# FFN norm weight replicated by TensorE into the PSUM region of the normalised rows, in place of the per-tile SBUF loads

A Trainium2 kernel in raw Bass, reviewed for correctness before it was run.

## The reference

~~~python
import math
import jax
import jax.numpy as jnp
from jax import lax
import numpy as np
D_MODEL = 1024
BATCH = 1
SEQ = 1024
DEPTH = 1
DEC_BATCH = 8
DEC_SEQ = 4
PAST_LEN = 4096
PAGE_SIZE = 128
MIX_WIDTH = D_MODEL
ATTN_HEADS = 8
ATTN_KV_HEADS = 2
HEAD_DIM = 64
GQA_GROUP = ATTN_HEADS // ATTN_KV_HEADS
ATTN_WIDTH = ATTN_HEADS * HEAD_DIM
KV_WIDTH = ATTN_KV_HEADS * HEAD_DIM
WINDOW = 128
ATTN_BLOCK = WINDOW
ATTN_SCALE = HEAD_DIM ** -0.5
REL_BUCKETS = 32
REL_MAX_DIST = WINDOW
HG_WIDTH = MIX_WIDTH - ATTN_WIDTH
HG_HEADS = 4
HG_DK = HG_WIDTH // HG_HEADS
HG_DV = HG_WIDTH // HG_HEADS
HG_CHUNK = 64
PEER_HEADS = 8
PEER_NKEYS = 128
PEER_EXPERTS = PEER_NKEYS * PEER_NKEYS
PEER_DKEY = 256
PEER_HALF = PEER_DKEY // 2
PEER_TOPK = 16
PEER_BLOCK = 128
EPS = 1e-6
IN_WIDTH = ATTN_WIDTH + 2 * KV_WIDTH + 4 * HG_WIDTH
SPLITS = [ATTN_WIDTH, ATTN_WIDTH + KV_WIDTH, ATTN_WIDTH + 2 * KV_WIDTH,
          ATTN_WIDTH + 2 * KV_WIDTH + HG_WIDTH, ATTN_WIDTH + 2 * KV_WIDTH + 2 * HG_WIDTH,
          ATTN_WIDTH + 2 * KV_WIDTH + 3 * HG_WIDTH]
F32 = jnp.float32
kernel_name = 'hymba_swa_hgrn2_peer_step'
def rmsnorm(x, w):
    xf = x.astype(F32)
    y = xf * lax.rsqrt(jnp.mean(xf * xf, axis=-1, keepdims=True) + EPS)
    return (y * w.astype(F32)).astype(x.dtype)
def t5_bucket(dist):
    n = jnp.maximum(dist, 0)
    max_exact = REL_BUCKETS // 2
    nf = jnp.maximum(n, 1).astype(F32)
    large = max_exact + (jnp.log(nf / max_exact) / math.log(REL_MAX_DIST / max_exact)
                         * (REL_BUCKETS - max_exact)).astype(jnp.int32)
    large = jnp.minimum(large, REL_BUCKETS - 1)
    return jnp.where(n < max_exact, n, large)
def rel_bias(dist, table):
    q_len, k_len = dist.shape
    b = table.astype(F32)[t5_bucket(dist)]
    return jnp.transpose(b, (2, 0, 1)).reshape(ATTN_KV_HEADS, GQA_GROUP, q_len, k_len)
def sink_softmax(s, mask, sinks):
    sink = sinks.astype(F32).reshape(ATTN_KV_HEADS, GQA_GROUP, 1, 1)
    s = jnp.where(mask, s, -jnp.inf)
    m = jnp.maximum(jnp.max(s, axis=-1, keepdims=True), sink)
    p = jnp.exp(s - m)
    return p / (jnp.sum(p, axis=-1, keepdims=True) + jnp.exp(sink - m))
def swa_prompt(q, k, v, sinks, rel_table):
    bsz, seq = q.shape[:2]
    nb = seq // ATTN_BLOCK
    qb = q.reshape(bsz, nb, ATTN_BLOCK, ATTN_KV_HEADS, GQA_GROUP, HEAD_DIM)
    kb = k.reshape(bsz, nb, ATTN_BLOCK, ATTN_KV_HEADS, HEAD_DIM)
    vb = v.reshape(bsz, nb, ATTN_BLOCK, ATTN_KV_HEADS, HEAD_DIM)
    pad = ((0, 0), (1, 0), (0, 0), (0, 0), (0, 0))
    kk = jnp.concatenate([jnp.pad(kb[:, :-1], pad), kb], axis=2)
    vv = jnp.concatenate([jnp.pad(vb[:, :-1], pad), vb], axis=2)
    s = jnp.einsum('bnqhgd,bnkhd->bnhgqk', qb, kk).astype(F32) * ATTN_SCALE
    dist = (jnp.arange(ATTN_BLOCK)[:, None] + ATTN_BLOCK) - jnp.arange(2 * ATTN_BLOCK)[None, :]
    kpos = jnp.arange(nb)[:, None] * ATTN_BLOCK - ATTN_BLOCK + jnp.arange(2 * ATTN_BLOCK)[None, :]
    mask = ((dist >= 0) & (dist <= WINDOW))[None] & (kpos >= 0)[:, None, :]
    p = sink_softmax(s + rel_bias(dist, rel_table), mask[:, None, None], sinks)
    o = jnp.einsum('bnhgqk,bnkhd->bnqhgd', p, vv.astype(F32))
    return o.reshape(bsz, seq, ATTN_WIDTH)
def swa_sample(q, k, v, k_buf, v_buf, sinks, rel_table):
    bsz, t = q.shape[:2]
    wb = k_buf.shape[1]
    kk = jnp.concatenate([k_buf.astype(k.dtype), k], axis=1)
    vv = jnp.concatenate([v_buf.astype(v.dtype), v], axis=1)
    qg = q.reshape(bsz, t, ATTN_KV_HEADS, GQA_GROUP, HEAD_DIM)
    s = jnp.einsum('bqhgd,bkhd->bhgqk', qg, kk).astype(F32) * ATTN_SCALE
    dist = (wb + jnp.arange(t))[:, None] - jnp.arange(wb + t)[None, :]
    mask = (dist >= 0) & (dist <= WINDOW)
    p = sink_softmax(s + rel_bias(dist, rel_table), mask, sinks)
    o = jnp.einsum('bhgqk,bkhd->bqhgd', p, vv.astype(F32)).reshape(bsz, t, ATTN_WIDTH)
    return o, kk[:, t:], vv[:, t:]
def hgrn2_chunked(q, k, logf, v, s0, chunk):
    bsz, t = q.shape[:2]
    n = t // chunk
    def split(a):
        a = a.reshape(bsz, n, chunk, HG_HEADS, a.shape[-1])
        return jnp.transpose(a, (1, 0, 3, 2, 4))
    idx = jnp.arange(chunk)
    causal = (idx[:, None] >= idx[None, :])[:, :, None]
    def step(state, inp):
        qc, kc, gc, vc = inp
        b = jnp.cumsum(gc, axis=-2)
        dec = jnp.exp(jnp.where(causal, b[:, :, :, None, :] - b[:, :, None, :, :], -jnp.inf))
        a = jnp.einsum('bhtk,bhtsk,bhsk->bhts', qc, dec, kc)
        o = jnp.einsum('bhts,bhsv->bhtv', a, vc) + jnp.einsum('bhtk,bhkv->bhtv', qc * jnp.exp(b), state)
        b_last = b[:, :, -1:, :]
        state = jnp.exp(b_last[:, :, 0, :])[..., None] * state + jnp.einsum(
            'bhsk,bhsv->bhkv', kc * jnp.exp(b_last - b), vc)
        return state, o
    s_new, o = lax.scan(step, s0, (split(q), split(k), split(logf), split(v)))
    o = jnp.transpose(o, (1, 0, 3, 2, 4)).reshape(bsz, t, HG_HEADS, HG_DV)
    return o, s_new
def peer(x2d, w_q, sub_keys, u, v):
    n_tok, d = x2d.shape
    nblk = -(-n_tok // PEER_BLOCK)
    xp = jnp.pad(x2d, ((0, nblk * PEER_BLOCK - n_tok), (0, 0))).reshape(nblk, PEER_BLOCK, d)
    keys = sub_keys.astype(F32)
    def blk(xb):
        qry = (xb @ w_q).astype(F32).reshape(PEER_BLOCK, PEER_HEADS, 2, PEER_HALF)
        sc = jnp.einsum('thcd,hcnd->thcn', qry, keys)
        sv, si = lax.top_k(sc, PEER_TOPK)
        cand = sv[:, :, 0, :, None] + sv[:, :, 1, None, :]
        cidx = si[:, :, 0, :, None] * PEER_NKEYS + si[:, :, 1, None, :]
        fv, fi = lax.top_k(cand.reshape(PEER_BLOCK, PEER_HEADS, PEER_TOPK * PEER_TOPK), PEER_TOPK)
        eidx = jnp.take_along_axis(cidx.reshape(PEER_BLOCK, PEER_HEADS, PEER_TOPK * PEER_TOPK), fi, axis=-1)
        gate = jax.nn.softmax(fv, axis=-1)
        ue = u[eidx]
        ve = v[eidx]
        act = jax.nn.gelu(jnp.einsum('thkd,td->thk', ue, xb).astype(F32), approximate=False)
        return jnp.einsum('thk,thkd->td', (gate * act).astype(xb.dtype), ve)
    y = lax.map(blk, xp).reshape(nblk * PEER_BLOCK, d)
    return y[:n_tok]
def decoder_layer(x, cache, lb, norm_mix_w, w_in, sinks, rel_table, hg_norm_w, w_o,
                  norm_ffn_w, peer_w_q, peer_sub_keys, peer_u, peer_v):
    bsz, t, _ = x.shape
    xn = rmsnorm(x, norm_mix_w)
    proj = xn @ w_in
    q_a, k_a, v_a, q_h, f_h, i_h, g_h = jnp.split(proj, SPLITS, axis=-1)
    q_a = q_a.reshape(bsz, t, ATTN_HEADS, HEAD_DIM)
    k_a = k_a.reshape(bsz, t, ATTN_KV_HEADS, HEAD_DIM)
    v_a = v_a.reshape(bsz, t, ATTN_KV_HEADS, HEAD_DIM)
    if cache is None:
        attn = swa_prompt(q_a, k_a, v_a, sinks, rel_table)
        wb = min(WINDOW, t)
        k_new, v_new = k_a[:, t - wb:], v_a[:, t - wb:]
        s0 = jnp.zeros((bsz, HG_HEADS, HG_DK, HG_DV), F32)
    else:
        k_buf, v_buf, s_prev = cache
        attn, k_new, v_new = swa_sample(q_a, k_a, v_a, k_buf, v_buf, sinks, rel_table)
        s0 = s_prev.astype(F32)
    fgate = lb + (1.0 - lb) * jax.nn.sigmoid(f_h.astype(F32))
    heads = lambda a: a.reshape(bsz, t, HG_HEADS, -1)
    o_h, s_new = hgrn2_chunked(heads(jax.nn.silu(q_h.astype(F32))), heads(1.0 - fgate),
                               heads(jnp.log(fgate)), heads(i_h.astype(F32)), s0,
                               math.gcd(t, HG_CHUNK))
    o_h = o_h * lax.rsqrt(jnp.mean(o_h * o_h, axis=-1, keepdims=True) + EPS)
    o_h = o_h.reshape(bsz, t, HG_WIDTH) * hg_norm_w.astype(F32) * jax.nn.silu(g_h.astype(F32))
    mix = jnp.concatenate([attn.astype(x.dtype), o_h.astype(x.dtype)], axis=-1) @ w_o
    h = x + mix
    hn = rmsnorm(h, norm_ffn_w)
    y = h + peer(hn.reshape(bsz * t, D_MODEL), peer_w_q, peer_sub_keys, peer_u, peer_v).reshape(bsz, t, D_MODEL)
    return y, k_new.astype(x.dtype), v_new.astype(x.dtype), s_new.astype(x.dtype)
def setup_inputs(seed: int = 0) -> dict:
    key = jax.random.key(seed)
    ks = jax.random.split(key, 18)
    def nrm(k, shape, scale):
        return jax.random.normal(k, shape, F32) * scale
    win_buf = min(WINDOW, PAST_LEN)
    return {
        'x_prompt': nrm(ks[0], (BATCH, SEQ, D_MODEL), 1.0),
        'x_sample': nrm(ks[1], (DEC_BATCH, DEC_SEQ, D_MODEL), 1.0),
        'cache_k_win': nrm(ks[2], (DEPTH, DEC_BATCH, win_buf, ATTN_KV_HEADS, HEAD_DIM), 1.0),
        'cache_v_win': nrm(ks[3], (DEPTH, DEC_BATCH, win_buf, ATTN_KV_HEADS, HEAD_DIM), 1.0),
        'state_hgrn': nrm(ks[4], (DEPTH, DEC_BATCH, HG_HEADS, HG_DK, HG_DV), 0.5),
        'norm_mix_w': 1.0 + nrm(ks[5], (DEPTH, D_MODEL), 0.02),
        'w_in': nrm(ks[6], (DEPTH, D_MODEL, IN_WIDTH), D_MODEL ** -0.5),
        'attn_sinks': nrm(ks[7], (DEPTH, ATTN_HEADS), 0.5),
        'rel_bias_table': nrm(ks[8], (REL_BUCKETS, ATTN_HEADS), 0.5),
        'hg_lb': nrm(ks[9], (DEPTH + 1, HG_WIDTH), 0.1),
        'hg_norm_w': 1.0 + nrm(ks[10], (DEPTH, HG_WIDTH), 0.02),
        'w_o': nrm(ks[11], (DEPTH, MIX_WIDTH, D_MODEL), MIX_WIDTH ** -0.5),
        'norm_ffn_w': 1.0 + nrm(ks[12], (DEPTH, D_MODEL), 0.02),
        'peer_w_q': nrm(ks[13], (DEPTH, D_MODEL, PEER_HEADS * PEER_DKEY), D_MODEL ** -0.5),
        'peer_sub_keys': nrm(ks[14], (DEPTH, PEER_HEADS, 2, PEER_NKEYS, PEER_HALF), PEER_HALF ** -0.5),
        'peer_u': nrm(ks[15], (DEPTH, PEER_EXPERTS, D_MODEL), D_MODEL ** -0.5),
        'peer_v': nrm(ks[16], (DEPTH, PEER_EXPERTS, D_MODEL), 0.5),
        'norm_final_w': 1.0 + nrm(ks[17], (D_MODEL,), 0.02),
    }
def reference(x_prompt, x_sample, cache_k_win, cache_v_win, state_hgrn, norm_mix_w, w_in,
              attn_sinks, rel_bias_table, hg_lb, hg_norm_w, w_o, norm_ffn_w, peer_w_q,
              peer_sub_keys, peer_u, peer_v, norm_final_w):
    lower_bounds = jnp.cumsum(jax.nn.softmax(hg_lb.astype(F32), axis=0), axis=0)
    xp, xs = x_prompt, x_sample
    kp_l, vp_l, sp_l, ks_l, vs_l, ss_l = [], [], [], [], [], []
    for l in range(DEPTH):
        weights = (lower_bounds[l], norm_mix_w[l], w_in[l], attn_sinks[l], rel_bias_table, hg_norm_w[l],
                   w_o[l], norm_ffn_w[l], peer_w_q[l], peer_sub_keys[l], peer_u[l], peer_v[l])
        xp, kp, vp, sp = decoder_layer(xp, None, *weights)
        xs, ksm, vsm, ssm = decoder_layer(xs, (cache_k_win[l], cache_v_win[l], state_hgrn[l]), *weights)
        kp_l.append(kp)
        vp_l.append(vp)
        sp_l.append(sp)
        ks_l.append(ksm)
        vs_l.append(vsm)
        ss_l.append(ssm)
    y_prompt = rmsnorm(xp, norm_final_w)
    y_sample = rmsnorm(xs, norm_final_w)
    return (y_prompt, y_sample, jnp.stack(kp_l), jnp.stack(vp_l), jnp.stack(sp_l),
            jnp.stack(ks_l), jnp.stack(vs_l), jnp.stack(ss_l))
_drawn_inputs = setup_inputs
def setup_inputs(seed=0):
    import zlib
    import numpy as np
    out = dict(_drawn_inputs(seed))
    spreads = {}
    factors = {'attn_sinks': 25.521, 'norm_final_w': 8.105}
    for name, (base, spread) in spreads.items():
        noise = np.random.default_rng([zlib.crc32(name.encode()), seed]).standard_normal(out[name].shape)
        drawn = base * np.exp(spread * noise) if base else spread * noise
        out[name] = jnp.asarray(drawn.astype(out[name].dtype))
    for name, factor in factors.items():
        out[name] = (out[name] * factor).astype(out[name].dtype)
    return out
~~~

## The kernel before

This version passed the check below.

Parts that the change does not touch are left out, as marked.

~~~python
from contextlib import ExitStack
import numpy as np
import concourse.bass as bass
from concourse import mybir
F32 = mybir.dt.float32
I32 = mybir.dt.int32
U32 = mybir.dt.uint32
U8 = mybir.dt.uint8
BF16 = mybir.dt.bfloat16
ALU = mybir.AluOpType
ACT = mybir.ActivationFunctionType
AX = mybir.AxisListType
P = 128
D = 1024
DC = D // P
SEQ, DEC_B, DEC_T = 1024, 8, 4
NS = DEC_B * DEC_T
TILES = SEQ // P
TOK = SEQ + NS
HEADS, KV, DH = 8, 2, 64
GRP = HEADS // KV
SCALE = DH ** -0.5
HG = 4
BUCKETS, WINDOW = 32, 128
NEG = -1.0e30
CHUNKS = 22
C_Q, C_K, C_V, C_QH, C_F, C_I, C_G = 0, 4, 5, 6, 10, 14, 18
PH, TOPK = 8, 16
PICKS = PH * TOPK
WIDE, NARROW = 4, 4
FLAT = WIDE * TOPK
CANDS = FLAT + (TOPK - WIDE) * NARROW
LEVELS = [64, 32, 16, 8, 4, 2, 1]
NL = len(LEVELS) + 1
LOWEST = -3.0e38
EPS = 1e-6
RING = 15
U_SETS = {0: (0, 1, 2, 3, 12), 1: (8,), 4: (9, 10)}
V_SETS = {0: (4, 5, 6, 7, 14, 13), 4: (11,)}
V_LAG = 2
DIAGS = 3
ACTS = 16
SUM_LAG = 2
SIDE, SIDE_LAG = 2 * P, 3
SGRP = P // NS
S_OFF = (C_G + 4 - 1) * NS
S_NEXT = S_OFF + D + NS
# ... lines 48 to 50 left out
LATER = 2 * CHUNKS
BLOCK_AT = {-1: [96 + 2 * b for b in range(6)],
# ... lines 53 to 56 left out
FOLD_AT = [40 + 2 * c for c in range(2 * PH)]
EARLY = {5: (0, 1), 6: (2, 3, 4), 7: (5, 6, 7, 8), 8: (9, 10, 11, 12), 9: (13,), 10: (14, 15), 11: (16, 17), 12: (18,),
         13: (19,), 14: (20, 21, 22), 15: (23, 24), 16: (25, 26), 17: (27, 28, 29), 18: (30, 31), 19: (32, 33), 20: (34,), 21: (35, 36)}
FIRST_LEFT = 37
SKEW = 3 * P
ORDER = [0, 1, 2, 3, 4, TILES, 5, 6, 7]
TURN_AFTER = [1, 3, 5, 7, 9, 11, 13]
BIAS_AFTER = [1, 3]
SKIP_M = 14
STATE_AT = [0, 2, 4, 7, 9, 11, 14, 16]
MIX, TURN, SCALED, SUMMED, SQUARED, NORMED, NORM_TURN, NORM_KEPT = range(1000, 1008)
W_O, SCORE, KEPT, TOP, CAND, PLACES, CAND_TOP, SPLIT, ONE_HOT, GATE, PICK, GATED = range(1100, 2300, 100)
def late_times(mix, w_o, summed, score, kept, top, cand, cand_top, split, one_hot, gate, pick):
    t = {MIX: mix, TURN: mix + 1, SCALED: mix + 2, SUMMED: summed, SQUARED: summed + 1, NORM_TURN: summed + 1,
         NORM_KEPT: summed + 2, NORMED: summed + 3, CAND: cand, PLACES: cand + 1, SPLIT: split, GATE: gate, PICK: pick, GATED: pick + 1}
# ... lines 72 to 78 left out
TIMES_FIRST = {k: k for k in range(59)} | late_times(
    56, lambda c: 59 + c // 2, 67, lambda c: 72 + 3 * c // 4, lambda g: 78 + 6 * g, lambda g, x: 79 + 6 * g + x,
    99, lambda j: 100 + 2 * j, 108, 110, 104, 116)
TIMES_NEAR = {k: k for k in range(28)} | {20: 9, 29: 13, 30: 14} | {k: k - 10 for k in range(32, 56)} | late_times(
    46, lambda c: 49 + c // 2, 58, lambda c: 63 + 3 * c // 4, lambda g: 69 + 6 * g, lambda g, x: 70 + 6 * g + 2 * x,
    92, lambda j: 94 + 3 * j, 106, 107, 108, 113)
TIMES_FAR = {1: -34, 4: -22, 6: -19, 8: -16, 10: -9, 20: -7, 12: -6, 14: -4, 16: -3, 17: -2, 18: -1, 19: 0, 29: 1, 21: 2,
# ... lines 86 to 88 left out
TIMES_SAMPLE = {1: -24, 5: -22, 2: -18, 4: -15, 6: -13, 7: -12, 10: -11, 9: -10, 11: -8, 12: -6, 13: -4, 14: -2, 17: -1, 15: 0,
# ... lines 90 to 137 left out
U_SLOTS = ring_table(U_SETS)
V_SLOTS = ring_table(V_SETS)
# ... lines 140 to 147 left out
def build(nc, a):
    proj = nc.dram_tensor("proj", (TILES, P, CHUNKS, P), F32, kind="Internal").ap()
    skewed = nc.dram_tensor("skewed", (HEADS * P * SKEW,), F32, kind="Internal").ap()
    proj_s = nc.dram_tensor("proj_s", (P, CHUNKS, NS), F32, kind="Internal").ap()
    xn_dram = nc.dram_tensor("xn_dram", (P, DC * PASS3), F32, kind="Internal").ap()
    ctx = ExitStack()
    with ctx:
        def sb(name, shape, dt=F32):
            return ctx.enter_context(nc.sbuf_tensor(name, shape, dt))
        def sem(name):
            return ctx.enter_context(nc.semaphore(name))
# ... lines 159 to 178 left out
        ps = ctx.enter_context(nc.psum_tensor("ps", [P, 8, 512], F32))
        Y = [ps[:, 0, :], ps[:, 1, :]]
        F = [ps[:, 4 + n, :] for n in range(4)]
        hn_u = ps[:, 2:4, :].rearrange("p b x -> p (b x)")
        SCORE_BANK = (2, 3, 0, 1)
# ... lines 184 to 193 left out
        rmax, nmax, den, esink = vec(GRP), vec(HEADS), vec(HEADS), vec(HEADS)
        decay, ssq4 = vec(HG), vec(HG)
        ssq, rstd = vec(1), vec(1)
        ssq_y, rstd_y = vec(1), vec(1)
        gsum, iota16 = vec(PH), vec(TOPK)
        tsel, tab_rep, bsel = vec(DEC_T), vec(HEADS), vec(DEC_B)
        fold = vec(NS)
        staged_s = vec(NS)
        assert taken[0] <= 200
        names = """consts_in w_o_in w_q_in x_a0 x_a1 masks_in masks_kept a_root a_scaled a_turned a_kept w_a0 w_a1 w_a2 w_a3 w_b0 w_b1
            i_turned i_kept g_turned g_kept keys_in m_mm m_kept_a m_kept_v bias_mm bias_kept bias_out bias_in wp_done kept proj_out0 proj_out1 block kept_b proj_out proj_out_odd
            ident_in parked xn_in table_in
            x_in proj_in w_ffn_in w_fin_in kv_shifted turned kept_ig v_kept
            scores s_masked p_ready p_turned p_kept pv mix_attn
            hg_f hg_ln hg_k lev_d lev_e lev_q lev_mm lev_kept
            qe_exp qe_ready kd_d kd_exp kd_ready kd_turned kd_kept hg_out s_new rms_root mix_ready
            mix_turned mix_kept h_mm h_ready ssq_root rstd_ready h_turned h_t_kept hn_taken
            sc_mm sc_kept gate_d gate_exp topk_done
            sc_done y_taken y_root y_ready y_out
            dots diag_ready vsum side_sum idx_done own_dve own_act rows_written
            caches_in cache_out out_kv k7_turned k7_kept set_up lb_shifted lb_exp s_turned s_tab_ready s_bias_mm s_bias_kept
            st_in0 st_in1 st_in2 st_out0 st_out1 st_out2 kdm_ready st_mm st_new ot_kept ot_turned o_kept""".split()
        S = {n: sem(n) for n in names}
        row_in = [sem(f"row_in{n}") for n in range(RING)]
        ring = rows[:, :].rearrange("p (r d) -> p r d", d=D)
# ... lines 219 to 248 left out
        xn_3 = rows[:, 12 * D - DC * PASS3:12 * D]
        staged_odd = rows[:, 7 * D:7 * D + PASS3]
        staged_s_odd = rows[:, 7 * D + PASS3:7 * D + PASS2]
        wp = [rows[:, (12 + n) * D:(13 + n) * D].rearrange("p (c n) -> p c n", c=DC) for n in range(2)]
        wp_later = [bias[:, n * D:(n + 1) * D].rearrange("p (c n) -> p c n", c=DC) for n in range(2)]
        w_first = wp + [w_o[:, n, :].rearrange("p (c n) -> p c n", c=DC) for n in range(2)]
        xn_first = xn_3_first.rearrange("p (c t) -> p c t", c=DC)
        place_of = {0: (xn_1, 0), 1: (xn_1, P), 2: (xn_2, 0), 3: (xn_2, P), 4: (xn_2, 2 * P), TILES: (xn_2, 3 * P),
                    5: (xn_first, 0), 6: (xn_first, P), 7: (xn_first, 2 * P)}
        table = resid[1][0:BUCKETS + 1, :].rearrange("p (h q) -> p h q", h=HEADS)
        bucket_of = resid[0][0:BUCKETS + 1, 0:SKEW]
        replicated = [r2[:, 0:4 * SKEW], bias[:, 0:4 * SKEW]]
        w_ffn = [rows[:, 14 * D:15 * D] if f == 0 else r3[:, :] for f in range(TILES + 1)]
        w_fin = r2[:, D:2 * D]
        y_squares = [r2[:, D:2 * D] if w < TILES - 1 else r2[:, 0:D] for w in range(TILES + 1)]
        kc_t = bias[:, 0:D]
        vc = bias[:, D:2 * D].rearrange("p (b x) -> p b x", b=DEC_B)
        s_probs = r2[:, 0:D + NS]
        s_probs_t = [r2[:, D + NS + c * P:D + NS + (c + 1) * P] if c < 7 else
                     r1[:, S_NEXT + 652 + (c - 7) * P:S_NEXT + 652 + (c - 6) * P] for c in range(9)]
        s_mask = r1[:, S_OFF:S_NEXT]
        s_bias = r1[:, S_NEXT:S_NEXT + 264].rearrange("p (g j) -> p g j", g=KV)
        s_oh = r1[:, S_NEXT + 264:S_NEXT + 396]
        s_tab = r1[:, S_NEXT + 396:S_NEXT + 652]
        k7_out, k_s_out = staged[:, 0:P], staged[0:NS, P:2 * P]
# ... lines 274 to 286 left out
        def _(sp):
# ... lines 288 to 298 left out
            token_tile(0)
            sp.dma_start(ident[:, :], a["ident"]).then_inc(S["ident_in"], 16)
            sp.dma_start(w_mix, a["norm_mix_t"]).then_inc(S["ident_in"], 16)
            token_tile(1)
            sp.dma_start(masks, a["level_masks"]).then_inc(S["masks_in"], 16)
            for dst, src in ((mix_scale[:, 4:8], "hg_norm_t"), (lb_in, "hg_lb_t"), (sinks, "sinks"), (sinks_s, "sinks_s"),
                             (iota16, "iota16"), (tsel, "tsel"), (tab_rep, "table_rep"), (bsel, "bsel"), (fold, "fold")):
                sp.dma_start(dst, a[src]).then_inc(S["consts_in"], 16)
            sp.dma_start(w_ffn_t, a["norm_ffn"][0, :].rearrange("(c p) -> p c", p=P), allow_slow_non_contiguous=True).then_inc(S["consts_in"], 16)
            sp.dma_start(table[0:BUCKETS, :, :], a["table"]).then_inc(S["table_in"], 16)
            sp.dma_start(bucket_of, a["bucket_of"]).then_inc(S["table_in"], 16)
# ... lines 310 to 319 left out
            for part in (6, 7):
                cs = slice(2 * part, 2 * part + 2)
                sp.dma_start(w_sc[:, cs, :], w_q_t[:, cs, :]).then_inc(S["w_q_in"], 16)
            sp.wait_ge(S["a_kept"], 2 * (TILES + 1))
            sp.dma_start(xn_dram, xn_3_first).then_inc(S["parked"], 16)
            sp.wait_ge(S["masks_kept"], 1)
            sp.wait_ge(S["wp_done"], CHUNKS)
            sp.dma_start(w_o[:, :, :], a["w_o"].rearrange("(c p) n -> p c n", p=P)).then_inc(S["w_o_in"], 16)
            def finish(w):
                if w < TILES - 1:
                    sp.wait_ge(S["y_root"], w + 1)
                    sp.dma_start(w_fin, a["norm_final"]).then_inc(S["w_fin_in"], 16)
                sp.wait_ge(S["y_ready"], w + 1)
                sp.dma_start(a["y_sample"] if is_sample(w) else y_tiles[w], resid[w % 2][0:ntok(w), :]).then_inc(S["y_out"], 16)
            def load_w_ffn(f):
                sp.wait_ge(S["topk_done"], f + 1)
                sp.dma_start(w_ffn[f], a["norm_ffn"]).then_inc(S["w_ffn_in"], 16)
            def load_proj(f):
                sp.wait_ge(S["sc_done"], f)
                if f == 1:
                    for j in range(2):
                        sp.wait_ge(S[f"proj_out{j}"], 16 * (CHUNKS // 2))
                if f == 2:
                    sp.wait_ge(S["proj_out_odd"], stores_before(CHUNKS, True))
                    sp.wait_ge(S["proj_out"], stores_before(CHUNKS))
                if f == 5:
                    sp.wait_ge(S["proj_out"], stores_before(LATER))
                sp.dma_start(pj, proj[f, :, 0:CHUNKS - 1, :]).then_inc(S["proj_in"], 16)
                if f == 2:
                    load_w_ffn(f - 1)
                sp.wait_ge(S["kv_shifted"], f + 1)
                sp.dma_start(k_t[:, 1, :], proj[f, :, CHUNKS - 1, :]).then_inc(S["proj_in"], 16)
                if f >= 2 and f - 2 in BLOCK_AT:
                    sp.wait_ge(S["block"], blocks_before(f - 1, 0))
                    load_bias()
            def load_sample(f):
                sp.wait_ge(S["sc_done"], f)
                sp.wait_ge(S["s_new"], f)
                sp.dma_start(spj, proj_s[:, 0:CHUNKS - 1, :]).then_inc(S["proj_in"], 16)
                sp.dma_start(s_mask, a["s_mask"]).then_inc(S["caches_in"], 16)
                sp.dma_start(s_oh, a["s_onehot"]).then_inc(S["caches_in"], 16)
                sp.dma_start(a["v_win_prompt"], v_n[:, 1, :]).then_inc(S["out_kv"], 16)
                sp.dma_start(a["state_prompt"], state[:, :, :]).then_inc(S["out_kv"], 16)
                sp.wait_ge(S["k7_kept"], 1)
                sp.dma_start(k_t[:, 1, 0:NS], proj_s[:, CHUNKS - 1, :]).then_inc(S["proj_in"], 16)
                sp.dma_start(a["k_win_prompt"], k7_out).then_inc(S["out_kv"], 16)
            def load_caches():
# ... lines 367 to 371 left out
            def sample_caches(f):
                sp.wait_ge(S["v_kept"], f + 2)
                for b in range(DEC_B):
                    sp.dma_start(a["k_win_sample"][b, WINDOW - DEC_T:WINDOW, :],
# ... lines 376 to 395 left out
            for p in periods:
# ... lines 397 to 401 left out
                sample = f is not None and is_sample(f)
                if sample:
                    sample_caches(f)
                if w is not None:
                    finish(w)
                    if sample:
                        sample_state(2)
                    sp.wait_ge(S["y_out"], 16 * w + 16)
                if f is not None:
                    if f == 0:
                        sp.wait_ge(S["bias_mm"], 2)
                    sp.dma_start(resid[f % 2][0:ntok(f), :], a["x_sample"] if sample else x_tiles[f]).then_inc(S["x_in"], 16)
                    if f == 0:
                        sp.dma_start(w_ffn[f], a["norm_ffn"]).then_inc(S["w_ffn_in"], 16)
                    if f == TILES - 1:
                        sp.wait_ge(S["h_ready"], f + 1)
                        load_caches()
                    if sample:
                        sample_states()
                    elif is_sample(f + 1):
                        load_sample(f + 1)
                    else:
                        load_proj(f + 1)
                    if f >= 2:
                        load_w_ffn(f)
                    if sample:
                        sp.dma_start(w_fin, a["norm_final"]).then_inc(S["w_fin_in"], 16)
            sp.wait_ge(S["y_out"], 16 * (TILES + 1))
            sp.wait_ge(S["out_kv"], 16 * (3 + 2 * DEC_B))
            sp.wait_ge(S["cache_out"], 32)
        @block.gpsimd
        def _(pool):
            def store_1(c, j):
                nc.gpsimd.dma_start(proj[1, :, place(c), :], staged_1[j]).then_inc(S[f"proj_out{j}"], 16)
            def gather_u(g, k):
                slot, earlier, use = U_SLOTS[PICKS * g + k]
                if use == 1 and slot in (12, 13):
                    pool.wait_ge(S["block"], len(BLOCK_AT[-1]))
                if earlier is not None:
                    pool.wait_ge(S["dots"], earlier + 1)
                nc.gpsimd.indirect_dma_start(
                    ring[:, slot, :], None, a["peer_u"],
                    bass.IndirectOffsetOnAxis(ap=idx[g % 2][:, k:k + 1], axis=0), engine_sem=S["rows_written"])\
                    .then_inc(row_in[slot], 16)
            def gather_v(g, k):
                slot, earlier, use = V_SLOTS[PICKS * g + k]
                if use == 1 and slot in (12, 13):
                    pool.wait_ge(S["block"], len(BLOCK_AT[-1]))
                if use == 1 and slot == 14:
                    pool.wait_ge(S["hn_taken"], 1)
                if use == 1 and slot == 7:
                    pool.wait_ge(S["proj_out_odd"], stores_before(len(BLOCK_AT[-1]), True))
                if earlier is not None:
                    pool.wait_ge(S["vsum"], earlier + 1)
                    if earlier < PICKS * TILES:
                        pool.wait_ge(S["side_sum"], earlier + 1)
                nc.gpsimd.indirect_dma_start(
                    ring[:, slot, :], None, a["peer_v"],
                    bass.IndirectOffsetOnAxis(ap=idx[g % 2][:, k:k + 1], axis=0), engine_sem=S["rows_written"])\
                    .then_inc(row_in[slot], 16)
            for n in range(4):
                nc.gpsimd.dma_start(w_first[n], a["w_in"][n]).then_inc(S[f"w_a{n}"], 16)
            for c in range(CHUNKS):
                nxt = c + 4 if c + 4 < CHUNKS else c - (CHUNKS - 2) if c >= CHUNKS - 2 else None
                pool.wait_ge(S["wp_done"], c + 1)
                if nxt is not None:
                    nc.gpsimd.dma_start(w_first[c % 4 if c < CHUNKS - 2 else c % 2], a["w_in"][nxt])\
                        .then_inc(S[f"w_a{c % 4 if c < CHUNKS - 2 else c % 2}"], 16)
                pool.wait_ge(S["kept"], c + 1)
                store_1(c, c % 2)
            for j in range(2):
                pool.wait_ge(S[f"proj_out{j}"], 16 * (CHUNKS // 2))
            pool.wait_ge(S["parked"], 16)
            for g in range(TILES + 1):
                pool.wait_ge(S["idx_done"], g + 1)
                if g == 1:
                    pool.wait_ge(S["block"], CHUNKS)
                if g == 4:
                    pool.wait_ge(S["block"], LATER)
                for k in range(steps_of(g) + V_LAG):
                    if k < steps_of(g):
# ... lines 483 to 486 left out
        def _(act):
# ... lines 488 to 506 left out
            def keep_first(c):
# ... lines 508 to 510 left out
                if c >= 2:
                    act.wait_ge(S[f"proj_out{j}"], 16 * (c // 2))
                nc.scalar.activation(staged_1[j], ps[:, 2 + j, P:2 * P], ACT.Copy).then_inc(S["kept"], 1)
            def keep_fold(c):
                act.wait_ge(S["m_mm"], c + 1)
# ... lines 516 to 552 left out
            def front(k, f):
                first = f == 0
                n = NS if is_sample(f) else P
                if not is_sample(f):
                    if k == 1 and not first:
                        act.wait_ge(S["pv"], 2 * f)
                        nc.scalar.activation(v_n[:, 0, :], v_n[:, 1, :], ACT.Copy)
                        nc.scalar.activation(k_t[:, 0, :], k_t[:, 1, :], ACT.Copy).then_inc(S["kv_shifted"], 1)
                    if k == 1 and first:
                        nc.scalar.activation(k_t[:, 0, 0:1], eps, ACT.Copy).then_inc(S["kv_shifted"], 1)
                    if k == 6 and first:
                        act.wait_ge(S["turned"], 1)
                        nc.scalar.activation(v_n[:, 1, :], F[2][:, 0:P], ACT.Copy).then_inc(S["v_kept"], 1)
                    if k == 20 and first:
                        act.wait_ge(S["kept"], C_F + 4)
                        nc.scalar.activation(slots(C_QH, 4), slots(C_QH, 4), ACT.Silu)
                        nc.scalar.activation(slots(C_F, 4), slots(C_F, 4), ACT.Sigmoid).then_inc(S["kept_ig"], 1)
                    if k == 32 and first:
                        act.wait_ge(S["i_turned"], 1)
# ... lines 572 to 575 left out
                    if k == 6 and not first:
                        act.wait_ge(S["turned"], f + 1)
                        act.wait_ge(S["proj_in"], 32 * f)
                        nc.scalar.activation(slots(C_I, 4), F[0].rearrange("p (c t) -> p c t", c=4), ACT.Copy)
                        nc.scalar.activation(slots(C_G, 4), F[1].rearrange("p (c t) -> p c t", c=4), ACT.Silu)
                        nc.scalar.activation(v_n[:, 1, :], F[2][:, 0:P], ACT.Copy).then_inc(S["v_kept"], 1)
                        nc.scalar.activation(slots(C_QH, 4), slots(C_QH, 4), ACT.Silu)
                        nc.scalar.activation(slots(C_F, 4), slots(C_F, 4), ACT.Sigmoid).then_inc(S["kept_ig"], 1)
                    for kv in range(KV):
                        if k == 12 + 7 * kv:
# ... lines 586 to 592 left out
                    if k == 29:
                        act.wait_ge(S["hg_f"], f + 1)
                        if f:
                            act.wait_ge(S["hn_taken"], f)
                        nc.scalar.activation(cum.rearrange("p (c t) -> p c t", c=4), slots(C_F, 4), ACT.Ln)\
                          .then_inc(S["hg_ln"], 1)
# ... lines 599 to 630 left out
                for g in range(4):
                    if k == KEPT + g and not is_sample(f):
                        act.wait_ge(S["sc_mm"], 4 * f + g + 1)
                        act.wait_ge(S["rstd_ready"], f + 1)
                        nc.scalar.activation(sc[:, 4 * g:4 * g + 4, :], F[SCORE_BANK[g]].rearrange("p (c t) -> p c t", c=4),
                                             ACT.Copy, scale=rstd).then_inc(S["sc_kept"], 1)
                if k == KEPT and is_sample(f):
                    act.wait_ge(S["sc_mm"], 4 * f + 4)
                    act.wait_ge(S["rstd_ready"], f + 1)
                    nc.scalar.activation(sc[:, 0:4, :], F[SCORE_BANK[0]].rearrange("p (c t) -> p c t", c=4),
                                         ACT.Copy, scale=rstd).then_inc(S["sc_kept"], 1)
                if k == GATE:
                    nh = heads_of(f)
# ... lines 644 to 646 left out
            def sample_front(k, f):
# ... lines 648 to 652 left out
                if k == 6:
                    act.wait_ge(S["turned"], f + 1)
                    act.wait_ge(S["out_kv"], 16 * 3)
                    nc.scalar.activation(v_n[0:NS, 1, :], F[2][0:NS, 0:P], ACT.Copy).then_inc(S["v_kept"], 1)
                    nc.scalar.activation(k_s_out, F[2][0:NS, P:2 * P], ACT.Copy).then_inc(S["v_kept"], 1)
                if k == 9:
                    act.wait_ge(S["s_bias_mm"], 1)
# ... lines 660 to 760 left out
        def _(pe):
# ... lines 762 to 830 left out
            def front(k, f):
# ... lines 832 to 836 left out
                else:
# ... lines 838 to 846 left out
                    if k == 38 and first:
                        pe.wait_ge(S["kept"], C_G + 4)
                        pe.wait_ge(S["mix_attn"], 1)
                        for c in range(4):
                            last = nc.tensor.transpose(F[2][:, P * c:P * (c + 1)], slots(C_G + c, 1)[:, 0, :], ident[:, :])
                        last.then_inc(S["g_turned"], 1)
                    if k == 4 and not first:
                        pe.wait_ge(S["proj_in"], 32 * f)
                        pe.wait_ge(S["kept_b"], blocks_before(*time_of(k, f)))
                        for c in range(4):
                            nc.tensor.transpose(F[0][:, P * c:P * (c + 1)], slots(C_I + c, 1)[:, 0, :], ident[:, :])
                        for c in range(4):
                            nc.tensor.transpose(F[1][:, P * c:P * (c + 1)], slots(C_G + c, 1)[:, 0, :], ident[:, :])
                        nc.tensor.transpose(F[2][:, 0:P], slots(C_V, 1)[:, 0, :], ident[:, :]).then_inc(S["turned"], 1)
                    for kv in range(KV):
                        part = slice(DH * kv, DH * (kv + 1))
                        base = 2 if kv == 0 else 0
                        if k == 8 + 4 * kv:
                            pe.wait_ge(*((S["v_kept"], 1) if first else (S["kept_ig"], f + 1)))
                            pe.wait_ge(S["kv_shifted"], f + 1)
                            for j in range(GRP):
                                last = nc.tensor.matmul(F[base + j // 2][:, 256 * (j % 2) + P * lo:256 * (j % 2) + 256],
# ... lines 869 to 878 left out
                        if k == 18 + 7 * kv:
                            pe.wait_ge(S["p_kept"], 2 * f + kv + 1)
                            pe.wait_ge(S["v_kept"], f + 1)
                            for j in range(GRP):
                                h = GRP * kv + j
# ... lines 884 to 935 left out
                if k == NORM_TURN:
                    pe.wait_ge(S["h_ready"], f + 1)
                    turn(F[0], resid[f % 2][:, 0:512], 4, n)
                    turn(F[1], resid[f % 2][:, 512:1024], 4, n).then_inc(S["h_turned"], 1)
                if SCORE <= k < SCORE + 4 * DC:
                    g, d = divmod(k - SCORE, DC)
# ... lines 942 to 951 left out
            def sample_front(k, f):
                m_step = k + SKIP_M
                if k == 1:
                    pe.wait_ge(S["sc_kept"], 4 * f)
                    nc.tensor.transpose(F[3][:, 0:P], k_t[:, 1, :], ident[:, :]).then_inc(S["k7_turned"], 1)
                if k == 4:
                    pe.wait_ge(S["proj_in"], 32 * f)
                    nc.tensor.transpose(F[2][0:NS, 0:P], slots(C_V, 1, spj)[:, 0, :], ident[:, :])
                    nc.tensor.transpose(F[2][0:NS, P:2 * P], k_t[:, 1, 0:NS], ident[:, :]).then_inc(S["turned"], 1)
                if k == 7:
                    pe.wait_ge(S["s_tab_ready"], 2)
# ... lines 963 to 968 left out
                for kv in range(KV):
                    part = slice(DH * kv, DH * (kv + 1))
                    if k == 10 + 7 * kv:
                        if kv == 0:
                            pe.wait_ge(S["v_kept"], f + 2)
                        else:
                            pe.wait_ge(S["p_kept"], 2 * f + 1)
# ... lines 976 to 1006 left out
                for l in range(3):
                    if m_step == 50 + 2 * l:
# ... lines 1009 to 1013 left out
                        if l == 0:
                            pe.wait_ge(S["kept_ig"], f + 1)
                        else:
                            pe.wait_ge(S["lev_kept"], NL * f + l)
# ... lines 1018 to 1053 left out
            def add_row(g, k):
                n = PICKS * g + k
                m = ntok(g)
                if k == 0 and g:
                    pe.wait_ge(S["y_taken"], g)
                if k == 0 and g == 0:
                    pe.wait_ge(S["kept_b"], len(BLOCK_AT[-1]))
                pe.wait_ge(S["diag_ready"], n + 1)
                slot, _, use = V_SLOTS[n]
                pe.wait_ge(row_in[slot], 16 * use)
                for j in range(2):
                    lo = SIDE if j == 0 and not is_sample(g) else 0
                    last = nc.tensor.matmul(Y[j][0:m, lo:512], diag[:, n % DIAGS, 0:m], ring[:, slot, 512 * j + lo:512 * (j + 1)],
                                            start=(k == 0), stop=(k == steps_of(g) - 1))
                last.then_inc(S["vsum"], 1)
            for i in range(2):
                turn_tile(i)
            for c in range(CHUNKS):
                project(c)
                if c in TURN_AFTER:
                    turn_tile(2 + TURN_AFTER.index(c))
                if c in BIAS_AFTER:
                    spread_bias(BIAS_AFTER.index(c))
                for k in EARLY.get(c, ()):
                    front(k, 0)
            for p in periods:
                w, g, f = parts(p)
                for k in [*steps(p), *range(PICKS, PICKS + SUM_LAG)]:
                    if g is not None and 0 <= k - SUM_LAG < steps_of(g):
                        add_row(g, k - SUM_LAG)
                    if k < PICKS:
                        for label, tile in front_at(p, k):
                            front(label, tile)
                    if p == -1 and k in FOLD_AT:
                        fold_keys(FOLD_AT.index(k))
                    if block_at(p, k) is not None:
                        project_later(p, k, block_at(p, k))
        @block.vector
        def _(dve):
            own = Own(dve, S["own_dve"])
            mark, settle = own.mark, own.settle
            V = nc.vector
# ... lines 1096 to 1120 left out
            V.tensor_copy(level_masks[:, :, :], masks.rearrange("p (l t) -> p l t", l=NL)).then_inc(S["masks_kept"], 1)
            dve.wait_ge(S["consts_in"], 16 * 10)
            lb_e = lb_in.rearrange("p (r h) -> p r h", r=2)
            mark(V.tensor_tensor(lb, lb_e[:, 0, :], lb_e[:, 1, :], ALU.max))
# ... lines 1125 to 1172 left out
            def front(k, f):
# ... lines 1174 to 1178 left out
                else:
# ... lines 1180 to 1183 left out
                    if k == 20:
                        dve.wait_ge(S["kept_ig"], f + 1)
                        for h in range(HG):
                            last = V.tensor_scalar(slots(C_F, 4)[:, h, :], slots(C_F, 4)[:, h, :], oml[:, h:h + 1],
                                                   lb[:, h:h + 1], ALU.mult, ALU.add)
                        last.then_inc(S["hg_f"], 1)
                    if k == 27:
# ... lines 1191 to 1196 left out
                        V.tensor_tensor(mix[:, 0:512].rearrange("p (h d) -> p h d", h=HEADS),
                                        F[2].rearrange("p (h d) -> p h d", h=HEADS),
                                        den.unsqueeze(2).to_broadcast([P, HEADS, DH]), ALU.mult).then_inc(S["mix_attn"], 1)
                    if k == 30:
                        dve.wait_ge(S["hg_ln"], f + 1)
# ... lines 1202 to 1228 left out
                    if k == 47:
                        dve.wait_ge(S["lev_mm"], NL * f + 6)
                        c3 = cum.rearrange("p (c t) -> p c t", c=4)
                        V.tensor_tensor(lev[1].rearrange("p (c t) -> p c t", c=4),
                                        c3[:, :, P - 1:P].to_broadcast([P, HG, P]), c3, ALU.subtract).then_inc(S["kd_d"], 1)
                    if k == 49:
                        dve.wait_ge(S["kd_exp"], f + 1)
# ... lines 1236 to 1261 left out
                if k == SUMMED:
                    dve.wait_ge(S["h_mm"], 2 * f + 2)
                    dve.wait_ge(S["x_in"], 16 * f + 16)
                    for j in range(2):
                        cols = slice(512 * j, 512 * (j + 1))
# ... lines 1267 to 1277 left out
                if k == NORMED:
# ... lines 1279 to 1285 left out
                    else:
                        V.reciprocal(rstd, rstd).then_inc(S["rstd_ready"], 1)
                nh = heads_of(f)
                picks = TOPK * nh
# ... lines 1290 to 1346 left out
                if k == GATED:
# ... lines 1348 to 1352 left out
                    V.tensor_tensor(gate[f % 2][:, 0:picks].rearrange("p (h k) -> p h k", h=nh), fv[:, 0:nh],
                                    gsum[:, 0:nh].unsqueeze(2).to_broadcast([P, nh, TOPK]), ALU.mult).then_inc(S["topk_done"], 1)
                    dve.wait_ge(S["topk_done"], f + 1)
            def top16(values, best, places):
                for x, b in zip(values, best):
# ... lines 1358 to 1368 left out
            def sample_front(k, f):
# ... lines 1370 to 1409 left out
                if m_step == 43:
                    dve.wait_ge(S["kept_ig"], f + 1)
                    for h in range(HG):
                        last = V.tensor_scalar(slots(C_F, 4, spj)[:, h, :], slots(C_F, 4, spj)[:, h, :], oml[:, h:h + 1],
# ... lines 1414 to 1469 left out
            def dot(g, k):
                n = PICKS * g + k
                slot, _, use = U_SLOTS[n]
                dve.wait_ge(row_in[slot], 16 * use)
                if n >= ACTS:
                    dve.wait_ge(S["diag_ready"], n - ACTS + 1)
                col = act_g[:, n % ACTS:n % ACTS + 1]
                V.tensor_tensor_reduce(ring[:, slot, :], ring[:, slot, :], hn_u, 1.0, 0.0, ALU.mult, ALU.add, col).then_inc(S["dots"], 1)
            def side(g, k):
                n = PICKS * g + k
                slot, _, use = V_SLOTS[n]
                dve.wait_ge(S["diag_ready"], n + 1)
                dve.wait_ge(row_in[slot], 16 * use)
                if n:
                    dve.wait_ge(S["side_sum"], n)
# ... lines 1485 to 1487 left out
            def finish(k, w):
                m = ntok(w)
                taken, _, scaled = finish_steps(w)
                if k == taken:
                    dve.wait_ge(S["vsum"], PICKS * w + steps_of(w))
                    for j in range(2):
                        lo = SIDE if j == 0 and not is_sample(w) else 0
# ... lines 1495 to 1497 left out
                if k == scaled:
                    dve.wait_ge(S["y_root"], w + 1)
                    dve.wait_ge(S["w_fin_in"], 16 * min(w + 1, TILES))
                    mark(V.reciprocal(rstd_y[0:m, :], rstd_y[0:m, :]))
                    settle()
# ... lines 1503 to 1509 left out
            for p in periods:
# ... lines 1511 to 1516 left out
                    if w is not None and not is_sample(w) and k < SIDE_LAG:
                        side(w, PICKS + k - SIDE_LAG)
                    if w is not None:
                        finish(k, w)
                    for label, tile in front_at(p, k):
                        front(label, tile)
                    if p == -1 and k - 1 in FOLD_AT:
                        keep_fold(FOLD_AT.index(k - 1))
                if f is not None:
                    if g is not None:
                        dve.wait_ge(S["dots"], PICKS * (g + 1))
                    dve.wait_ge(S["rstd_ready"], f + 1)
                    dve.wait_ge(S["w_ffn_in"], 16 * f + 16)
                    if is_sample(f):
                        for r in range(SGRP):
                            mark(V.scalar_tensor_tensor(hn_u[NS * r:NS * (r + 1), :], resid[f % 2][0:NS, :], rstd[0:NS, :],
                                                        w_ffn[f][0:NS, :], ALU.mult, ALU.mult))
                        settle()
                    else:
                        V.scalar_tensor_tensor(hn_u, resid[f % 2][:, :], rstd, w_ffn[f], ALU.mult, ALU.mult)\
                            .then_inc(S["hn_taken"], 1)
                        dve.wait_ge(S["hn_taken"], f + 1)
def bucket(dist):
    exact = BUCKETS // 2
    n = np.maximum(dist, 0)
    nf = np.maximum(n, 1).astype(np.float32)
    step = np.log(nf / np.float32(exact)) / np.float32(np.log(WINDOW / exact)) * np.float32(BUCKETS - exact)
    return np.where(n < exact, n, np.minimum(exact + step.astype(np.int32), BUCKETS - 1))
def constants():
    dist = 2 * P - 1 - np.arange(SKEW)
    valid = (dist >= 0) & (dist <= WINDOW)
    bucket_of = np.zeros((BUCKETS + 1, SKEW), np.float32)
# ... lines 1549 to 1561 left out
    return {
# ... lines 1563 to 1565 left out
        "iota16": np.tile(np.arange(TOPK, dtype=np.float32), (P, 1)),
# ... lines 1567 to 1570 left out
        "s_mask": np.tile(np.where(flat, 0.0, NEG).astype(np.float32), (GRP, 1)),
    }
def layout(i):
# ... lines 1574 to 1578 left out
    return {
# ... lines 1580 to 1590 left out
        "norm_ffn": np.tile(i["norm_ffn_w"], (P, 1)),
        "norm_final": np.tile(i["norm_final_w"], (P, 1)),
        "sinks": np.tile(sinks, (P, 1)),
        "sinks_s": np.repeat(sinks.reshape(KV, GRP).T, NS, axis=0),
        "table": np.repeat(i["rel_bias_table"][:, :, None], P, axis=2),
        "table_rep": np.tile(i["rel_bias_table"], (DEC_T, 1)),
# ... lines 1597 to 1601 left out
OUTS = {"y_prompt": (SEQ, D), "y_sample": (NS, D), "k_win_prompt": (WINDOW, P), "v_win_prompt": (WINDOW, P),
        "state_prompt": (P, HG, P), "k_win_sample": (DEC_B, WINDOW, P), "v_win_sample": (DEC_B, WINDOW, P),
        "state_out": (DEC_B, P, HG * P)}
def kernel(**inputs):
# ... lines 1606 to 1610 left out
    for name, array in (layout(given) | constants()).items():
        array = np.ascontiguousarray(array)
        arrays[f"in_{name}"] = array
        aps[name] = nc.dram_tensor(f"in_{name}", array.shape, mybir.dt.from_np(array.dtype), kind="ExternalInput").ap()
    for name, shape in OUTS.items():
        aps[name] = nc.dram_tensor(f"out_{name}", shape, F32, kind="ExternalOutput").ap()
# ... lines 1617 to 1626 left out
~~~

## The change

The kernel used to DMA a 128-row copy of the FFN norm weight into SBUF for every tile, using ring slot 14 for the first tile and `r3` for the others. The new version rebuilds that copy on TensorE from the column-form `w_ffn_t` that is already resident: eight identity matmuls with a broadcast stationary operand fill `hn_u` in PSUM. VectorE then multiplies residual, `rstd` and weight in place in `hn_u`. This removes nine loads, a wait in the gather queue and the SBUF traffic behind them.

~~~diff
--- before.py
+++ after.py
@@ -202,9 +202,9 @@
         assert taken[0] <= 200
         names = """consts_in w_o_in w_q_in x_a0 x_a1 masks_in masks_kept a_root a_scaled a_turned a_kept w_a0 w_a1 w_a2 w_a3 w_b0 w_b1
             i_turned i_kept g_turned g_kept keys_in m_mm m_kept_a m_kept_v bias_mm bias_kept bias_out bias_in wp_done kept proj_out0 proj_out1 block kept_b proj_out proj_out_odd
             ident_in parked xn_in table_in
-            x_in proj_in w_ffn_in w_fin_in kv_shifted turned kept_ig v_kept
+            x_in proj_in w_spread w_fin_in kv_shifted turned kept_ig v_kept
             scores s_masked p_ready p_turned p_kept pv mix_attn
             hg_f hg_ln hg_k lev_d lev_e lev_q lev_mm lev_kept
             qe_exp qe_ready kd_d kd_exp kd_ready kd_turned kd_kept hg_out s_new rms_root mix_ready
             mix_turned mix_kept h_mm h_ready ssq_root rstd_ready h_turned h_t_kept hn_taken
@@ -257,9 +257,8 @@
                     5: (xn_first, 0), 6: (xn_first, P), 7: (xn_first, 2 * P)}
         table = resid[1][0:BUCKETS + 1, :].rearrange("p (h q) -> p h q", h=HEADS)
         bucket_of = resid[0][0:BUCKETS + 1, 0:SKEW]
         replicated = [r2[:, 0:4 * SKEW], bias[:, 0:4 * SKEW]]
-        w_ffn = [rows[:, 14 * D:15 * D] if f == 0 else r3[:, :] for f in range(TILES + 1)]
         w_fin = r2[:, D:2 * D]
         y_squares = [r2[:, D:2 * D] if w < TILES - 1 else r2[:, 0:D] for w in range(TILES + 1)]
         kc_t = bias[:, 0:D]
         vc = bias[:, D:2 * D].rearrange("p (b x) -> p b x", b=DEC_B)
@@ -330,11 +329,8 @@
                     sp.wait_ge(S["y_root"], w + 1)
                     sp.dma_start(w_fin, a["norm_final"]).then_inc(S["w_fin_in"], 16)
                 sp.wait_ge(S["y_ready"], w + 1)
                 sp.dma_start(a["y_sample"] if is_sample(w) else y_tiles[w], resid[w % 2][0:ntok(w), :]).then_inc(S["y_out"], 16)
-            def load_w_ffn(f):
-                sp.wait_ge(S["topk_done"], f + 1)
-                sp.dma_start(w_ffn[f], a["norm_ffn"]).then_inc(S["w_ffn_in"], 16)
             def load_proj(f):
                 sp.wait_ge(S["sc_done"], f)
                 if f == 1:
                     for j in range(2):
@@ -344,10 +340,8 @@
                     sp.wait_ge(S["proj_out"], stores_before(CHUNKS))
                 if f == 5:
                     sp.wait_ge(S["proj_out"], stores_before(LATER))
                 sp.dma_start(pj, proj[f, :, 0:CHUNKS - 1, :]).then_inc(S["proj_in"], 16)
-                if f == 2:
-                    load_w_ffn(f - 1)
                 sp.wait_ge(S["kv_shifted"], f + 1)
                 sp.dma_start(k_t[:, 1, :], proj[f, :, CHUNKS - 1, :]).then_inc(S["proj_in"], 16)
                 if f >= 2 and f - 2 in BLOCK_AT:
                     sp.wait_ge(S["block"], blocks_before(f - 1, 0))
@@ -410,10 +404,8 @@
                 if f is not None:
                     if f == 0:
                         sp.wait_ge(S["bias_mm"], 2)
                     sp.dma_start(resid[f % 2][0:ntok(f), :], a["x_sample"] if sample else x_tiles[f]).then_inc(S["x_in"], 16)
-                    if f == 0:
-                        sp.dma_start(w_ffn[f], a["norm_ffn"]).then_inc(S["w_ffn_in"], 16)
                     if f == TILES - 1:
                         sp.wait_ge(S["h_ready"], f + 1)
                         load_caches()
                     if sample:
@@ -421,11 +413,10 @@
                     elif is_sample(f + 1):
                         load_sample(f + 1)
                     else:
                         load_proj(f + 1)
-                    if f >= 2:
-                        load_w_ffn(f)
                     if sample:
+                        sp.wait_ge(S["topk_done"], f + 1)
                         sp.dma_start(w_fin, a["norm_final"]).then_inc(S["w_fin_in"], 16)
             sp.wait_ge(S["y_out"], 16 * (TILES + 1))
             sp.wait_ge(S["out_kv"], 16 * (3 + 2 * DEC_B))
             sp.wait_ge(S["cache_out"], 32)
@@ -446,10 +437,8 @@
             def gather_v(g, k):
                 slot, earlier, use = V_SLOTS[PICKS * g + k]
                 if use == 1 and slot in (12, 13):
                     pool.wait_ge(S["block"], len(BLOCK_AT[-1]))
-                if use == 1 and slot == 14:
-                    pool.wait_ge(S["hn_taken"], 1)
                 if use == 1 and slot == 7:
                     pool.wait_ge(S["proj_out_odd"], stores_before(len(BLOCK_AT[-1]), True))
                 if earlier is not None:
                     pool.wait_ge(S["vsum"], earlier + 1)
@@ -1065,8 +1054,18 @@
                     lo = SIDE if j == 0 and not is_sample(g) else 0
                     last = nc.tensor.matmul(Y[j][0:m, lo:512], diag[:, n % DIAGS, 0:m], ring[:, slot, 512 * j + lo:512 * (j + 1)],
                                             start=(k == 0), stop=(k == steps_of(g) - 1))
                 last.then_inc(S["vsum"], 1)
+            def spread_norm(g, f):
+                if g is None:
+                    pe.wait_ge(S["kept"], CHUNKS)
+                    pe.wait_ge(S["consts_in"], 16 * 10)
+                else:
+                    pe.wait_ge(S["dots"], PICKS * (g + 1))
+                for c in range(DC):
+                    last = nc.tensor.matmul(hn_u[:, P * c:P * (c + 1)], w_ffn_t[:, c:c + 1].to_broadcast([P, P]), ident[:, :],
+                                            start=True, stop=True)
+                last.then_inc(S["w_spread"], 1)
             for i in range(2):
                 turn_tile(i)
             for c in range(CHUNKS):
                 project(c)
@@ -1078,8 +1077,10 @@
                     front(k, 0)
             for p in periods:
                 w, g, f = parts(p)
                 for k in [*steps(p), *range(PICKS, PICKS + SUM_LAG)]:
+                    if f is not None and k == (PICKS if f else BLOCK_AT[-1][0]):
+                        spread_norm(g, f)
                     if g is not None and 0 <= k - SUM_LAG < steps_of(g):
                         add_row(g, k - SUM_LAG)
                     if k < PICKS:
                         for label, tile in front_at(p, k):
@@ -1525,16 +1526,16 @@
                 if f is not None:
                     if g is not None:
                         dve.wait_ge(S["dots"], PICKS * (g + 1))
                     dve.wait_ge(S["rstd_ready"], f + 1)
-                    dve.wait_ge(S["w_ffn_in"], 16 * f + 16)
+                    dve.wait_ge(S["w_spread"], f + 1)
                     if is_sample(f):
-                        for r in range(SGRP):
+                        for r in reversed(range(SGRP)):
                             mark(V.scalar_tensor_tensor(hn_u[NS * r:NS * (r + 1), :], resid[f % 2][0:NS, :], rstd[0:NS, :],
-                                                        w_ffn[f][0:NS, :], ALU.mult, ALU.mult))
+                                                        hn_u[0:NS, :], ALU.mult, ALU.mult))
                         settle()
                     else:
-                        V.scalar_tensor_tensor(hn_u, resid[f % 2][:, :], rstd, w_ffn[f], ALU.mult, ALU.mult)\
+                        V.scalar_tensor_tensor(hn_u, resid[f % 2][:, :], rstd, hn_u, ALU.mult, ALU.mult)\
                             .then_inc(S["hn_taken"], 1)
                         dve.wait_ge(S["hn_taken"], f + 1)
 def bucket(dist):
     exact = BUCKETS // 2
~~~

## The check

The check is the build for the chip, then a run in the instruction-level simulator with its race detector on. The run must end, and the outputs must be finite and agree with the reference within bounds. The ways it can end:

A. it passes
B. a data race: two accesses to the same memory (SBUF, PSUM or DRAM) that nothing orders, a PSUM bank conflict among them
C. a semaphore race: a wait that different increments can meet, or an increment or clear that is not ordered with a wait and can change what the wait sees
D. deadlock or hang: instructions wait on each other for ever, whether the build finds the cycle, the simulator stops, or the run times out
E. NaN or inf turns up in an output or on the way
F. wrong values: finite, but they differ from the reference by more than the check allows
G. a read of memory that was never written or still holds another tile's data, or an access out of bounds
H. the build refuses the kernel: no space, an operand or instruction that the hardware rules do not allow, or a check of the builder such as low-precision accumulation
I. the chip stops the program with an error

## The review, before the run

**Layout.** `w_ffn_t` is loaded as `"(c p) -> p c"`, so column c holds w[128c+p]. With `w_ffn_t[:, c:c+1].to_broadcast([P, P])` stationary and `ident` moving, out[m, n] = w[128c+n] on every partition. Eight slices of 128 columns fill banks 2 and 3, four per bank, and none crosses a bank. Each matmul has `start=True, stop=True`. A later start clears only the bank's written-bits, not its data, so the earlier slices survive.

**Banks 2 and 3, f=0.** The spread runs at k=96 of period -1.
- ACT's `keep_first` reads these banks, and `kept >= CHUNKS` closes that.
- The key fold runs at k=40..70 on banks that are not shown. The score matmuls run at 72..95 (72 + 3·31//4 = 95) and consume the folded keys. They must therefore have waited for both keepers before TensorE reaches 96.
- The later projection blocks start at 96. The `kept_b` wait in `add_row` at g=0 points to the Y banks. The old VectorE write of `hn_u` had no `kept_b` wait, so blocks in banks 2/3 would already have raced.

**Banks 2 and 3, f>=1.** The spread runs at k=128 after `dots >= PICKS*(g+1)`, which is the last reader of the old rows. Here g is at most 7, always a full tile, so 128(g+1) is reached exactly. VectorE then waits `w_spread >= f+1`. There is one increment per f, nine in all.

**Deadlock.**
- TensorE now needs dot 127 before `add_row(126)`.
- Dot 127's own wait needs `diag_ready` only up to local 112, and `side` for row 123, ahead of it on VectorE, needs it up to local 124, which leads back to vsum 121.
- `gather_u(127)` follows `gather_v(124)`, whose earlier slot use is several rows back. That row was added well before step 128.
- The last `side` calls come in the next period. There is no cycle.

**Removed waits.**
- Slot 14 no longer holds the weight. Its first gather is still behind `idx_done`, `wp_done` and `parked`.
- `w_fin` for the sample lies in `r2` and relied on the removed helper's `topk_done` wait. That wait is now explicit: `sp.wait_ge(S["topk_done"], f + 1)`.
- The other `w_fin` loads follow `y_root`, hence the `y_squares` write to the same range, which VectorE's earlier `r2` work precedes.
- `w_fin_in` still counts 7 + 1 = 8 loads against `min(w + 1, TILES)`.
- The `k_t` load for tile 2 may now run earlier, but `kv_shifted` guards it.
- `sample_caches` and the state loads are not shown. They could have leaned on the old `topk_done` order, which is a small residual risk.

**Operand rules.** The VectorE instruction takes one PSUM tensor (`hn_u`) and one SBUF tensor (`resid`), plus a pointer scalar. The Trainium skill's PSUM page allows one PSUM tensor input. Input and output coincide element for element. The fp32 stationary operand has free step 0. The TensorE page's step limit concerns fast weight load, which does not apply to fp32, and nothing shown forbids a zero step.

**Sample replication (least trusted place).** Four instructions read `hn_u[0:NS, :]` and write partitions 96, 64, 32 and then 0. `reversed` keeps the weight alive until the last instruction, which overwrites it in place, so the values are right. No `settle()` stands between the three reads and that overwrite, so it is a write-after-read on one in-order engine. VectorE likely starts this overwrite only after the input of the three reads has streamed, so hardware order likely holds. A strict detector could object, and the old `dots` wait before rewriting `hn_u` hints at caution. The documented same-engine hazard, however, is read-after-write.

**Lifetime and numerics.** `w_ffn_t` must now live through period 7. Its definition is not shown, but it is loaded alongside the other small constants and nothing visible overwrites it. Multiplying by an identity leaves the weight as it was to fp32, so results should agree as before.

Chances: A 75%, B 12%, C 1%, D 2%, E 1%, F 3%, G 2%, H 3%, I 1%.

Forecast: A

## The result

The version passed the check. It also gave the right result on a Trainium2 chip.

## Which parts matter

Each of these was run through the same check:

- the change without its part at lines 261 to 336 (from `w_ffn = [rows[:, 14 * D:15 * D] if f == 0 else r3[:, :] for f in range`) of the kernel before: passed the check

## Why

The check passed. The places below carried the risk.

**Handing `hn_u` from VectorE to TensorE and back.** For f >= 1 the spread overwrites the previous tile's rows.
- The visible reader of those rows is `dot`, which ends in `.then_inc(S["dots"], 1)`.
- TensorE waits `pe.wait_ge(S["dots"], PICKS * (g + 1))` before its first matmul. Only full tiles, g = 0 to 7, precede an f >= 1, so 128 dots per tile meet the wait exactly.
- VectorE then waits `dve.wait_ge(S["w_spread"], f + 1)`. Each f gives one increment, on the last of eight matmuls.
- Without the `dots` wait, TensorE could write banks 2 and 3 while VectorE still read them (not run).

**No cycle at step 128.** In TensorE's code the spread stands before `add_row` for rows 126 and 127.
- Dot 127's own wait needs `diag_ready` only for 127 - 16 = 111, counted within the tile, and `side` for row 123, ahead of it on VectorE, needs it for row 123, which leads back to row 120, added by TensorE at step 122.
- Dot 127's gather follows the V gather for row 124. For g = 0 the V ring has six slots, so that gather waits for row 118 if the slots are used in turn (`ring_table` is not printed). TensorE added that row at step 120. The gather also waits on `side_sum` for that row, which a `SIDE_LAG` of 3 puts at VectorE's step 121, before dot 127.

**Sample rows.** The weight sits in partitions 0 to 31 as well as in the other three blocks, and all four instructions read `hn_u[0:NS, :]`.
- `for r in reversed(range(SGRP))` writes 96, 64 and 32 before block 0, so the weight survives until its last use.
- Forward order would replace the weight with normalised rows after the first instruction. The other three blocks would then be wrong (not run).

**The moved wait.** The old sample period reached the `w_fin` load only after `load_w_ffn(f)` had waited for `topk_done`.
- `w_fin` is `r2[:, D:2 * D]`. `s_probs` is `r2[:, 0:D + NS]` and most of `s_probs_t` follows it in `r2`, so the ranges overlap.
- The new `sp.wait_ge(S["topk_done"], f + 1)` keeps that order. Dropping it with the helper could have let the load land in the sample's working space, unless waits in the left-out lines of `sample_states` hold it back (not run).

**Constants and zero regions.** `consts_in` has nine loads in the loop plus `w_ffn_t`, so 16 * 10 is the full count. Each matmul is a complete group with `start=True`, so nothing accumulates on old rows.

**The part left out.** Keeping the `w_ffn` list and the `load_w_ffn` helper also passed. No call remains, so its lookup of the vanished `w_ffn_in` never runs. That part is clean-up and decides nothing about the spread.

**Not settled.** The banks of `project_later` and `fold_keys` are not printed. The pass fits blocks that stay out of banks 2 and 3 after step 96, but no run isolates it. No run isolates the removed slot 14 wait, the `dots` wait or the reversed order either.

## On a chip

The version also gave the right result on a Trainium2 chip, which speaks for that run and does not by itself prove each ordering. For the four unsettled sample instructions, the Trainium skill's page "VectorE: DVE Perf Modes" gives a model in which an instruction whose PSUM output starts in another quadrant than the last one waits for all earlier Vector instructions. The outputs start at 96, 64, 32 and 0, which fits, though no run shown measures it.

## The review in hindsight

The forecast was right. The deciding steps were the exact `dots` and `w_spread` counts, the finding that `reversed` keeps the weight in block 0 until its last read, and the finding that the new `topk_done` wait replaces the one lost with the helper.

One argument was weaker than stated: "The old VectorE write of `hn_u` had no `kept_b` wait, so blocks in banks 2/3 would already have raced." The old write stood at the end of period -1, while the spread stands at step 96, ahead of the blocks at 96 to 106. If VectorE itself emptied the blocks, the old write could have been ordered by VectorE's own waits, with no `kept_b` wait, and the same blocks would now overwrite the weight. Safety of the old, later write does not carry over to the new, earlier one. The lines that would settle it are left out.

The sample write-after-read was named as the least trusted place, with hardware order given as in-order streaming. The changing output quadrants give a firmer reason, as far as that page's model holds.

## What to carry to other kernels

When a helper that loads a buffer is removed, list every later instruction that relied on the wait inside it, and check that each keeps an order of its own, as the `w_fin` load does here through `topk_done`. When an operand moves into the buffer that the result overwrites, find the last read of each block and check that the write order leaves the shared block until the end. When a buffer's first write moves earlier, check again everything that touches it between the new point and the old one.
